# A change to a kernel

A Trainium2 kernel in raw Bass. Each change is traced through the code before it is run; then its result is given, and at the end why.

## The inputs

From the reference program:

~~~python
D_MODEL = 1024
BATCH = 1
SEQ = 256
DEPTH = 1
NORM_EPS = 1e-6
N_MOD = 6
MLA_HEADS = 8
MLA_Q_LORA = 768
MLA_KV_LORA = 256
MLA_NOPE = 64
MLA_ROPE = 32
MLA_QK = MLA_NOPE + MLA_ROPE
MLA_VDIM = 64
MLA_WIDTH = MLA_HEADS * MLA_VDIM
ROPE_THETA = 10000.0
ATTN_QBLOCK = 128
MOBA_HEADS = 8
MOBA_HDIM = 64
MOBA_WIDTH = MOBA_HEADS * MOBA_HDIM
MOBA_BLOCK = 256
MOBA_TOPK = 3
MOBA_QBLOCK = 32
D_MIX = MLA_WIDTH + MOBA_WIDTH
IN_WIDTHS = (MLA_Q_LORA, MLA_KV_LORA, MLA_ROPE, MOBA_WIDTH, MOBA_WIDTH, MOBA_WIDTH)
D_IN = sum(IN_WIDTHS)
REL_BUCKETS = 32
REL_MAX_DIST = 1024
PEER_NKEYS = 128
PEER_EXPERTS = PEER_NKEYS * PEER_NKEYS
PEER_HEADS = 8
PEER_TOPK = 16
PEER_DKEY = 128
PEER_HALF = PEER_DKEY // 2
PEER_TBLOCK = 128
kernel_name = "hymba_mla_moba_peer_adaln_layer"
_drawn_inputs = setup_inputs
def setup_inputs(seed: int = 0) -> dict:
    key = jax.random.key(seed)
    ks = jax.random.split(key, 20)
    f32 = jnp.float32
    def nrm(k, shape, scale):
        return jax.random.normal(k, shape, f32) * scale
    def gain(k, shape):
        return 1.0 + 0.02 * jax.random.normal(k, shape, f32)
    L, D = DEPTH, D_MODEL
    offset = jax.random.randint(ks[2], (BATCH, 1), 0, 1024, dtype=jnp.int32)
    return {
        "x": nrm(ks[0], (BATCH, SEQ, D), 1.0),
        "c": nrm(ks[1], (BATCH, D), 1.0),
        "positions": (jnp.arange(SEQ, dtype=jnp.int32)[None, :] + offset).astype(jnp.int32),
        "w_ada": nrm(ks[3], (L, D, N_MOD * D), 0.5 * D ** -0.5),
        "b_ada": nrm(ks[4], (L, N_MOD * D), 0.02),
        "g_mix": gain(ks[5], (L, D)),
        "w_in": nrm(ks[6], (L, D, D_IN), D ** -0.5),
        "g_qa": gain(ks[7], (L, MLA_Q_LORA)),
        "w_uq": nrm(ks[8], (L, MLA_Q_LORA, MLA_HEADS * MLA_QK), MLA_Q_LORA ** -0.5),
        "g_kva": gain(ks[9], (L, MLA_KV_LORA)),
        "w_ukv": nrm(ks[10], (L, MLA_KV_LORA, MLA_HEADS * (MLA_NOPE + MLA_VDIM)), MLA_KV_LORA ** -0.5),
        "rel_bias": nrm(ks[11], (REL_BUCKETS, MOBA_HEADS), 0.5),
        "w_out": nrm(ks[12], (L, D_MIX, D), D_MIX ** -0.5),
        "g_ffn": gain(ks[13], (L, D)),
        "w_pq": nrm(ks[14], (L, D, PEER_HEADS * PEER_DKEY), D ** -0.5),
        "peer_keys": nrm(ks[15], (L, PEER_HEADS, 2, PEER_NKEYS, PEER_HALF), PEER_HALF ** -0.5),
        "peer_u": nrm(ks[16], (L, PEER_EXPERTS, D), D ** -0.5),
        "peer_v": nrm(ks[17], (L, PEER_EXPERTS, D), PEER_HEADS ** -0.5),
        "g_final": gain(ks[18], (D,)),
    }
def setup_inputs(seed=0):
    import zlib
    import numpy as np
    out = dict(_drawn_inputs(seed))
    spreads = {}
    factors = {'b_ada': 3.813, 'g_mix': 8.0, 'g_qa': 8.0, 'g_kva': 8.0, 'g_ffn': 6.344, 'g_final': 2.914}
    for name, (base, spread) in spreads.items():
        noise = np.random.default_rng([zlib.crc32(name.encode()), seed]).standard_normal(out[name].shape)
        drawn = base * np.exp(spread * noise) if base else spread * noise
        out[name] = __import__('jax').numpy.asarray(drawn.astype(out[name].dtype))
    for name, factor in factors.items():
        out[name] = (out[name] * factor).astype(out[name].dtype)
    return out
~~~

## The kernel

This version passes the check below. Parts that the changes do not touch are left out, as marked.

~~~python
from contextlib import ExitStack
import numpy as np
import concourse.bass as bass
from concourse import mybir
F32 = mybir.dt.float32
F32R = mybir.dt.float32r
BF16 = mybir.dt.bfloat16
I32 = mybir.dt.int32
U32 = mybir.dt.uint32
ALU = mybir.AluOpType
ACT = mybir.ActivationFunctionType
AX = mybir.AxisListType
P = 128
T = 256
TT = T // P
D = 1024
KD = D // P
EPS = 1e-6
Q_LORA, KV_LORA = 768, 256
CQ, CKV = Q_LORA // P, KV_LORA // P
HEADS = 8
# ... lines 22 to 24 left out
PAIRS = HEADS // 2
NKEYS = 128
PH = 8
TOPK = 16
GT = 8
GROUPS = T // GT
# ... lines 31 to 36 left out
SH_A, SC_A, GT_A, SH_F, SC_F, GT_F = (KD * i for i in range(6))
ADA = 6 * KD
ADA_FIRST = 2 * KD
V_B, V_GMIX, V_GQA, V_GKVA, V_GFFN = 0, 48, 56, 62, 64
V_INV, V_SGN, V_EPS = 72, 73, 74
NVEC = 76
# ... lines 43 to 50 left out
TILES = ([("cq", i) for i in range(CQ)] + [("ckv", i) for i in range(CKV)] + [("kr", 0), ("kr", 1)]
         + [("mq", i) for i in range(PAIRS)] + [("mk", i) for i in range(PAIRS)]
         + [("mv", i) for i in range(TT)]
# ... lines 54 to 59 stand in the diff
    return TILES.index((kind, i))
def dve_reads(n):
    return sum(kind in DVE_READS for kind, _ in TILES[:n + 1])
def act_reads(n):
    return sum(kind in ACT_READS for kind, _ in TILES[:n + 1])
def build(nc, consts, vecs, c_row, positions, xT, w_ada, w_in, w_uq, w_ukv, rel, w_out, w_pq, keys, u_tab, v_tab,
          g_final, out):
    base = (nc.sbuf_base + 63) // 64 * 64
    def place(name, at, shape, dt=F32):
# ... lines 69 to 78 stand in the diff
    QR = place("QR", 2048, [P, HEADS, T])
    OT = place("OT", 4096, [P, KD, T])
    OTL = place("OTL", 4096, [P, KD, T], F32R)
    RT = place("RT", 4096, [P, 2, T])
    W_OP = place("W_OP", 6144, [P, KD + PH, D])
    W_OPL = place("W_OPL", 6144, [P, KD + PH, D], F32R)
    W_OPH = place("W_OPH", 28672, [P, 2, D], F32R)
    KEYS = place("KEYS", 24576, [P, PH, 2 * NKEYS])
    SC = place("SC", 28672, [P, TT * PH, 2, NKEYS])
# ... lines 88 to 96 left out
    AIU = place("AIU", 25600, [P, 2, TT * PH, TOPK], U32)
    AIF = place("AIF", 26112, [P, 2, TT * PH, TOPK])
    EQ = place("EQ", 26880, [P, 4, TOPK, TOPK])
    GSUM = place("GSUM", 27904, [P, TT * PH])
# ... lines 101 to 106 stand in the diff
    WH = place("WH", 34816, [P, 2, T], F32R)
    WL = place("WL", 35328, [P, 2, T], F32R)
    QM = place("QM", 36864, [P, HEADS, T])
    H2H = place("H2H", 36864, [P, KD, T], F32R)
    X1 = place("X1", 36864, [P, TT, D])
    KM = place("KM", 38912, [P, PAIRS, T])
    KN = place("KN", 39936, [P, PAIRS, T])
    H2L = place("H2L", 38912, [P, KD, T], F32R)
# ... lines 115 to 119 left out
    GTOK = place("GTOK", 40960, [P, TT * PH, TOPK])
    ITOK = place("ITOK", 41216, [P, 2, TT * PH, TOPK])
    RANKED = place("RANKED", 41728, [P, 3, T])
    J16 = place("J16", 42496, [P, TT, P], BF16)
    ID16 = place("ID16", 42624, [P, P], BF16)
# ... lines 125 to 130 stand in the diff
    HI = place("HI", 47104, [P, 2, D], F32R)
    OHJ = place("OHJ", 47104, [P, 2, GT, P])
    AWAY = place("AWAY", 49152, [P, 2, GT, P])
    SQ = place("SQ", 49152, [P, KD, T])
    PT = place("PT", 49152, [P, 2, 2, 2, P])
    LO = place("LO", 49152, [P, 2, D], F32R)
# ... lines 137 to 140 left out
    RSTD = place("RSTD", 51968, [P, T])
    CONST = place("CONST", 52224, [P, 512])
    IDENT, IOTA, MASK = CONST[:, 0:128], CONST[:, 128:256], CONST[:, 256:512]
    ONES = place("ONES", 52736, [P, P])
    VEC = place("VEC", 52864, [P, NVEC])
    MOD = place("MOD", 52952, [P, ADA])
    GAIN1 = place("GAIN1", 53000, [P, KD])
    GAIN2 = place("GAIN2", 53008, [P, KD])
    NMAX = place("NMAX", 53040, [P, 2, 2])
    SUM = place("SUM", 53048, [P, 2, 2])
    REC = place("REC", 53056, [P, 2, 2])
    SSQ = place("SSQ", 53064, [P, 3, TT])
    ANG = CQT
    with ExitStack() as ctx:
        PS = ctx.enter_context(nc.psum_tensor("PS", [P, 8, 512], F32))
# ... lines 156 to 172 stand in the diff
        s_y, s_x1, s_h2, s_h2h, s_h2l = (sem(n) for n in ("s_y", "s_x1", "s_h2", "s_h2h", "s_h2l"))
        s_q, s_qc, s_k, s_sc = (sem(n) for n in ("s_q", "s_qc", "s_k", "s_sc"))
        s_uh, s_ul, s_umm, s_gelu = (sem(n) for n in ("s_uh", "s_ul", "s_umm", "s_gelu"))
        s_tk, s_held, s_best, s_gexp, s_ranks, s_rt, s_ranked = (
            sem(n) for n in ("s_tk", "s_held", "s_best", "s_gexp", "s_ranks", "s_rt", "s_ranked"))
        s_diag, s_gtb, s_x1t, s_x1c, s_gtbc = (sem(n) for n in ("s_diag", "s_gtb", "s_x1t", "s_x1c", "s_gtbc"))
        s_z16, s_z, s_away, s_ohi, s_ohj, s_gmm, s_gated = (
            sem(n) for n in ("s_z16", "s_z", "s_away", "s_ohi", "s_ohj", "s_gmm", "s_gated"))
        s_vh, s_vl, s_vmm = sem("s_vh"), sem("s_vl"), sem("s_vmm")
        s_e1, s_e2, s_e3, s_e4, s_e5 = (sem(f"s_e{i}") for i in range(1, 6))
# ... lines 183 to 189 stand in the diff
            def load_ada(c):
                if c >= 4:
                    sp.wait_ge(s_ada, c - 3)
                sp.dma_start(RING[:, c % 4, :], w_ada[c]).then_inc(s_ring[c % 4], 16)
            def load_in(i):
                a, b = WIN_SPLIT[i], WIN_SPLIT[i + 1]
                sp.dma_start(W_IN[:, a:b].rearrange("p c k n -> p (c k n)"),
                             w_in[:, a * D:b * D]).then_inc(s_win[i], 16)
            for c in range(4):
                load_ada(c)
            sp.dma_start(XT[:], xT).then_inc(s_x, 16)
            sp.dma_start(VEC[:], vecs).then_inc(s_vec, 16)
            sp.dma_start(CONST[:], consts).then_inc(s_const, 16)
# ... lines 203 to 224 stand in the diff
                sp.dma_start(RING[:, j, :], u_tab[j]).then_inc(s_ring[j], 16)
            with sp.Fori(1, BLOCKS // 4) as i:
                for j in range(4):
                    sp.wait_ge(s_ul, i * 4 + j - 3)
                    sp.dma_start(RING[:, j, :], u_tab[bass.ds(i * 4 + j, 1)].rearrange("o p d -> (o p) d"))\
                      .then_inc(s_ring[j], 16)
            for j in range(4):
                sp.wait_ge(s_ul, BLOCKS - 3 + j)
                sp.dma_start(RING[:, j, :], v_tab[j]).then_inc(s_ring[j], 16)
            sp.wait_ge(s_umm, BLOCKS)
            sp.dma_start(GFB[:], g_final.partition_broadcast(P)).then_inc(s_gf, 16)
            with sp.Fori(1, BLOCKS // 4) as i:
                for j in range(4):
                    sp.wait_ge(s_vl, i * 4 + j - 3)
                    sp.dma_start(RING[:, j, :], v_tab[bass.ds(i * 4 + j, 1)].rearrange("o p d -> (o p) d"))\
                      .then_inc(s_ring[j], 16)
            for tt in range(TT):
                sp.wait_ge(s_e5, tt + 1)
                sp.dma_start(out[tt * P:(tt + 1) * P, :], EPI[:, tt, 0, :]).then_inc(s_out, 16)
            sp.wait_ge(s_out, 16 * TT)
        @block.gpsimd
        def _(pool):
            nc.gpsimd.memset(ONES[:], 1.0).then_inc(s_ones, 1)
            nc.gpsimd.memset(QM[:], 0.0).then_inc(s_zero, 1)
            pool.wait_ge(s_tile, 4)
# ... lines 250 to 252 left out
        def _(act):
            act.wait_ge(s_c, 16)
            nc.scalar.activation(SILU[:], SILU[:], ACT.Silu).then_inc(s_silu, 1)
# ... lines 256 to 278 stand in the diff
                    act.wait_ge(s_zero if kind == "mq" else s_zeroq, 1)
                    nc.scalar.copy(to[0:64, 2 * i, :], PS[0:64, bank, 0:T])
                    nc.scalar.copy(to[64:128, 2 * i + 1, :], PS[64:128, bank, 0:T]).then_inc(s_aread, 1)
                elif kind in ("mk", "kn"):
# ... lines 283 to 293 stand in the diff
                    act.wait_ge(s_y, c - 1)
                elif c >= KD + 2:
                    act.wait_ge(s_q, c - KD - 1)
                nc.scalar.copy(W_OPH[:, c % 2, :], W_OP[:, c, :]).then_inc(s_wh, 1)
            N = len(UNITS)
            for step in range(N + 3):
                if step < N:
# ... lines 301 to 305 left out
                    for j in range(2):
                        ins = nc.scalar.activation(PR[:, b, j, 0:W], S[:, b, j, 0:W], ACT.Exp,
                                                   bias=NMAX[:, b, j:j + 1], accum_out=SUM[:, b, j:j + 1])
# ... lines 309 to 318 left out
                if step >= 3:
# ... lines 320 to 323 left out
                    nc.scalar.copy(OT[64:128, g, qt * P:(qt + 1) * P], PS[64:128, b, P:2 * P]).then_inc(s_ot, 1)
                    if qt == TT - 1:
                        act.wait_ge(s_ot, u + 1)
                        nc.scalar.copy(OTH[:, g, :], OT[:, g, :]).then_inc(s_oth, 1)
                if step in (N, N + 1):
                    act.wait_ge(s_tile, len(TILES))
                    high(step - N)
            for d in range(KD):
# ... lines 332 to 349 stand in the diff
                    act.wait_ge(s_umm, at + j - 1)
                nc.scalar.copy(HI[:, j % 2, :], RING[:, j, :]).then_inc(s_uh, 1)
# ... lines 352 to 358 stand in the diff
                    u_step(j, i * 4)
            act.wait_ge(s_best, 1)
            nc.scalar.activation(GTOK[:], GTOK[:], ACT.Exp).then_inc(s_gexp, 1)
# ... lines 362 to 379 left out
            for b in range(4):
                act.wait_ge(s_x1t, b + 1)
                nc.scalar.copy(X1[:, b // 2, (b % 2) * 512:(b % 2 + 1) * 512], PS[:, b, :]).then_inc(s_x1c, 1)
# ... lines 383 to 390 left out
            def v_step(j, at, first=False):
                act.wait_ge(s_ring[j], at * 4 + ((ADA + BLOCKS) * 4 + 16))
# ... lines 393 to 396 left out
                nc.scalar.copy(HI[:, j % 2, :], RING[:, j, :]).then_inc(s_vh, 1)
# ... lines 398 to 406 left out
            for tt in range(TT):
                act.wait_ge(s_e2, tt + 1)
                nc.scalar.activation(EPI[:, tt, 0, :], EPI[:, tt, 1, :], ACT.Square,
                                     accum_out=SSQ[:, 0, tt:tt + 1]).then_inc(s_e3, 1)
            act.wait_ge(s_e3, TT)
            nc.scalar.activation(SSQ[:, 1, :], SSQ[:, 0, :], ACT.Sqrt, bias=VEC[:, V_EPS:V_EPS + 1],
                                 scale=1.0 / D).then_inc(s_e4, 1)
        @block.vector
        def _(dve):
            V = nc.vector
            done = [0]
            def step(ins):
# ... lines 419 to 438 stand in the diff
            step(V.tensor_scalar(ANG[:, 0, :], ANG[:, 1, :], VEC[:, V_INV:V_INV + 1], None, ALU.mult))
            step(V.tensor_scalar(ANG[:, 1, :], ANG[:, 0, :], 1.0 / TWO_PI, ROUND, ALU.mult, ALU.add))
            step(V.tensor_scalar(ANG[:, 1, :], ANG[:, 1, :], ROUND, None, ALU.subtract))
            for c in (C1, C2, C3):
                step(V.scalar_tensor_tensor(out=ANG[:, 0, :], in0=ANG[:, 1, :], scalar=-c, in1=ANG[:, 0, :],
                                            op0=ALU.mult, op1=ALU.add))
            step(V.tensor_scalar(ANG[:, 1, :], ANG[:, 0, :], PI_IN, -PI_IN, ALU.min, ALU.max))
# ... lines 446 to 463 stand in the diff
                dve.wait_ge(s_tile, n + 2)
                dve.wait_ge(s_rope, 1 + rotated[0])
                V.tensor_tensor(RT[:, 0, :], a, COS[:], ALU.mult).then_inc(s_dread, 1)
                V.tensor_tensor(RT[:, 1, :], b, SIN[:], ALU.mult).then_inc(s_dread, 1)
                dve.wait_ge(s_dread, dve_reads(n + 1))
                if i is None:
                    V.tensor_tensor(KR[:], RT[:, 0, :], RT[:, 1, :], ALU.add).then_inc(s_rope, 1)
                else:
                    for h in range(4):
                        r = slice(32 * h, 32 * h + 32)
# ... lines 474 to 509 stand in the diff
                V.tensor_tensor(W_OPL[:, c, :], W_OP[:, c, :], W_OPH[:, c % 2, :].bitcast(F32), ALU.subtract)\
                 .then_inc(s_wl, 1)
            def attention_low(g):
                dve.wait_ge(s_oth, g + 1)
                V.tensor_tensor(OTL[:, g, :], OT[:, g, :], OTH[:, g, :].bitcast(F32), ALU.subtract).then_inc(s_otl, 1)
# ... lines 515 to 520 stand in the diff
                    W = P * (qt + 1)
                    dve.wait_ge(s_s, u + 1)
                    if u >= 2:
                        dve.wait_ge(s_p, u - 1)
                    if g == PAIRS and qt == 0:
                        dve.wait_ge(s_bias, 16)
                        V.tensor_tensor(BT[:], BT[:], MASK.unsqueeze(1).broadcast_to([P, HEADS, T]), ALU.add)\
                         .then_inc(s_mask, 1)
                        dve.wait_ge(s_mask, 1)
                    if g < PAIRS:
                        V.scalar_tensor_tensor(out=S[:, b, :, 0:W],
# ... lines 532 to 534 left out
                                               op0=ALU.mult, op1=ALU.add).then_inc(s_sm, 1)
                    else:
                        h = 2 * (g - PAIRS)
                        V.scalar_tensor_tensor(out=S[:, b, :, 0:W],
                                               in0=PS[:, 4 + b, 0:2 * W].rearrange("p (j k) -> p j k", j=2),
                                               scalar=MOBA_SCALE, in1=BT[:, h:h + 2, T - W:T],
                                               op0=ALU.mult, op1=ALU.add).then_inc(s_sm, 1)
                    dve.wait_ge(s_sm, u + 1)
                    V.tensor_reduce(NMAX[:, b, :], S[:, b, :, 0:W], AX.X, ALU.max, negate=True).then_inc(s_nm, 1)
                if at >= 1:
                    u, b = at - 1, (at - 1) % 2
                    W = P * (UNITS[u][1] + 1)
                    dve.wait_ge(s_p, u + 1)
                    step(V.reciprocal(REC[:, b, :], SUM[:, b, :]))
# ... lines 549 to 554 stand in the diff
            low_part(1)
            for d in range(KD):
                dve.wait_ge(s_y, d + 1)
                V.scalar_tensor_tensor(out=XT[:, d, :], in0=PS[:, d % 4, 0:T],
# ... lines 559 to 568 stand in the diff
                dve.wait_ge(s_uh, at + j + 1)
                V.tensor_tensor(LO[:, j % 2, :], RING[:, j, :], HI[:, j % 2, :].bitcast(F32), ALU.subtract)\
                 .then_inc(s_ul, 1)
# ... lines 572 to 578 stand in the diff
                    ins.then_inc(s_tk, 1)
                    count[0] += 1
                def settled(steps):
# ... lines 582 to 587 stand in the diff
                    if n % 2 == 0:
                        settled(1)
# ... lines 590 to 689 left out
            def onehot_j(j, g):
# ... lines 691 to 693 left out
                V.scalar_tensor_tensor(out=OHJ[:, j], in0=PS[:, 2 * j:2 * j + 2, :].rearrange("p b (t i) -> p (b t) i", i=P),
                                       scalar=0.0, in1=RANKED[:, 0, bass.ds(g * GT, GT)].unsqueeze(2).broadcast_to([P, GT, P]),
                                       op0=ALU.is_equal, op1=ALU.mult).then_inc(s_ohj, 1)
# ... lines 697 to 712 left out
            def v_low(j, at):
# ... lines 714 to 716 left out
                V.tensor_tensor(WL[:, j % 2, :], AG[:, bass.ds(at + j, 1), :].rearrange("p o t -> p (o t)"),
                                WH[:, j % 2, :].bitcast(F32), ALU.subtract).then_inc(s_e1, 1)
# ... lines 719 to 724 left out
            for tt in range(TT):
                step(V.tensor_tensor(EPI[:, tt, 0, :], PS[:, 2 * tt:2 * tt + 2, :].rearrange("p a b -> p (a b)"), GTB[:],
                                     ALU.mult))
                V.tensor_tensor(EPI[:, tt, 1, :], EPI[:, tt, 0, :], X1[:, tt, :], ALU.add).then_inc(s_e2, 1)
# ... lines 729 to 731 left out
            for tt in range(TT):
                V.scalar_tensor_tensor(out=EPI[:, tt, 0, :], in0=EPI[:, tt, 1, :], scalar=SSQ[:, 2, tt:tt + 1],
                                       in1=GFB[:], op0=ALU.mult, op1=ALU.mult).then_inc(s_e5, 1)
        @block.tensor
        def _(pe):
            mm = nc.tensor.matmul
            def sum_squares(bank, first, count):
                for k in range(count):
                    ins = mm(PS[:, bank, 0:T], ONES[:], SQ[:, first + k, :], start=(k == 0), stop=(k == count - 1))
                ins.then_inc(s_ssq, 1)
# ... lines 742 to 781 stand in the diff
                    sum_squares(5, CQ, CKV)
            N = len(UNITS)
            pe.wait_ge(s_aread, act_reads(len(TILES) - 1))
            pe.wait_ge(s_rope, 4)
# ... lines 786 to 825 left out
            def in_parts(o, c, hi_ready, hi, lo_ready, lo):
                wh = W_OPH[:, c % 2, :].rearrange("p (k n) -> p k n", k=KD)
                wl = W_OPL[:, c, :].rearrange("p (k n) -> p k n", k=KD)
# ... lines 829 to 833 left out
                for k in range(KD):
                    if c % KD == 0:
                        pe.wait_ge(lo_ready, k + 1)
                    mm(o, wh[:, k, :], lo[:, k, :], start=False, stop=False)
                pe.wait_ge(s_wl, c + 1)
# ... lines 839 to 851 stand in the diff
                    pe.wait_ge(s_qc, h - 3)
                in_parts(PS[:, h % 4, 0:T], KD + h, s_h2h, H2H, s_h2l, H2L).then_inc(s_q, 1)
            pe.wait_ge(s_keys, 16)
            pe.wait_ge(s_root, 4)
            for n in range(TT * PH):
                tt, h = n // PH, n % PH
                pe.wait_ge(s_qc, h + 1 if tt == 0 else PH)
                if n >= 4:
                    pe.wait_ge(s_sc, n - 3)
                mm(PS[:, 4 + n % 4, 0:T], QP[:, h, tt * P:(tt + 1) * P], KEYS[:, h, :], start=True, stop=True).then_inc(s_k, 1)
            pe.wait_ge(s_h2l, KD)
            def u_block(j, at, first=False):
# ... lines 864 to 866 left out
                hi = HI[:, j % 2, :].rearrange("p (k e) -> p k e", k=KD)
                lo = LO[:, j % 2, :].rearrange("p (k e) -> p k e", k=KD)
# ... lines 869 to 924 left out
            for tt in range(TT):
                first, last = tt * GROUPS // TT, (tt + 1) * GROUPS // TT
# ... lines 927 to 964 left out
def kernel(x, c, positions, w_ada, b_ada, g_mix, w_in, g_qa, w_uq, g_kva, w_ukv, rel_bias, w_out, g_ffn, w_pq,
# ... lines 966 to 969 left out
    A = np.asarray
# ... lines 971 to 983 left out
    for at, v in ((V_B, A(b_ada)[0]), (V_GMIX, A(g_mix)[0]), (V_GQA, A(g_qa)[0]),
                  (V_GKVA, A(g_kva)[0]), (V_GFFN, A(g_ffn)[0])):
# ... lines 986 to 1005 left out
    kn = A(w_ukv)[0][:, (heads + np.arange(64)).ravel()]
# ... lines 1007 to 1010 left out
    rel = f(A(rel_bias)[t5_bucket(distance)].transpose(0, 2, 1))
# ... lines 1012 to 1031 left out
~~~

## The check

Each version is built for the chip and then run in the instruction-level simulator with its race detector on. The run must end, and the outputs must be finite and agree with the reference within bounds. A version can fail by a data race, a semaphore race, a deadlock, NaN or inf, wrong values, a read of memory that it has not written, or a refusal by the build. The simulator fills memory that was never written with NaN and refuses most reads of bytes that still belong to an earlier tile.

## Change 1, to the kernel above

~~~diff
--- before.py
+++ after.py
@@ -54,6 +54,17 @@
          + [("qn", i) for i in range(PAIRS)] + [("qr", i) for i in range(4)]
          + [("kn", i) for i in range(PAIRS)] + [("v", i) for i in range(TT)])
 Z_TILES = TILES.index(("qn", 0))
+Z_CHUNKS, UQ_CHUNKS = 22, 8
+CHUNKS = Z_CHUNKS + UQ_CHUNKS + 2
+def last_chunk(n):
+    kind, i = TILES[n]
+    if kind == "mv":
+        return Z_CHUNKS - 1
+    if kind in ("qn", "qr"):
+        return Z_CHUNKS + i + (PAIRS if kind == "qr" else 0)
+    if kind in ("kn", "v"):
+        return CHUNKS - 2 + (kind == "v")
+    return n
 DVE_READS = ("cq", "ckv", "kr", "qr")
 ACT_READS = ("mq", "mk", "mv", "qn", "kn", "v")
 def tile_no(kind, i=0):
@@ -69,10 +80,13 @@
         return nc.alloc_sbuf_tensor_at(name, shape, dt, offset=base + 4 * at)
     AG = place("AG", 0, [P, BLOCKS, T])
     W_IN = place("W_IN", 0, [P, 22, KD, P])
-    W_MV = W_IN[:, 18:22].rearrange("p c k n -> p (c k n)").rearrange("p (k n) -> p k n", k=KD)
     W_UQ = place("W_UQ", 22528, [P, 8, CQ, P])
-    W_UKV = place("W_UKV", 28672, [P, 4, CKV, P])
-    W_UV = place("W_UV", 29696, [P, CKV, 512])
+    W_UKV = place("W_UKV", 28672, [P, 2, D])
+    W_INL = place("W_INL", 0, [P, Z_CHUNKS, D], F32R)
+    W_UQL = place("W_UQL", 22528, [P, UQ_CHUNKS, CQ * P], F32R)
+    W_UKVL = place("W_UKVL", 28672, [P, 2, D], F32R)
+    CQH = place("CQH", 6144, [P, CQ + CKV, T], F32R)
+    RSTD2 = place("RSTD2", 31744, [P, T])
     SILU = place("SILU", 30720, [P, D])
     BT = place("BT", 22528, [P, HEADS, T])
     QN = place("QN", 0, [P, HEADS, T])
@@ -101,6 +115,7 @@
     GREC = place("GREC", 27920, [P, TT * PH])
     XT = place("XT", 32768, [P, KD, T])
     HT = place("HT", 34816, [P, KD, T])
+    HTL = place("HTL", 34816, [P, KD, T], F32R)
     OTH = place("OTH", 34816, [P, KD, T], F32R)
     OHI = place("OHI", 34816, [P, 2, GT, P])
     DIAG = place("DIAG", 34816, [P, KD, P])
@@ -125,6 +140,10 @@
     ONE16 = place("ONE16", 42688, [P, P], BF16)
     NI16 = place("NI16", 42752, [P, P], BF16)
     RING = place("RING", 43008, [P, 4, D])
+    HTH = place("HTH", 43008, [P, KD, T], F32R)
+    WZH = place("WZH", 45056, [P, 2, D], F32R)
+    WUH = place("WUH", 49152, [P, 2, D], F32R)
+    CQL = place("CQL", 47104, [P, CQ + CKV, T], F32R)
     CQT = place("CQT", 47104, [P, CQ + CKV, T])
     S = place("S", 47104, [P, 2, 2, T])
     PR = place("PR", 48128, [P, 2, 2, T])
@@ -156,17 +175,18 @@
         def sem(name):
             return ctx.enter_context(nc.semaphore(name))
         s_const, s_vec, s_pos, s_x, s_bias = (sem(n) for n in ("s_const", "s_vec", "s_pos", "s_x", "s_bias"))
-        s_win = [sem(f"s_win{i}") for i in range(5)]
+        s_win = [sem(f"s_win{i}") for i in range(6)]
         s_wuq, s_wukv, s_wout, s_wpq, s_keys = (sem(n) for n in ("s_wuq", "s_wukv", "s_wout", "s_wpq", "s_keys"))
         s_ring = [sem(f"s_ring{j}") for j in range(4)]
         s_gf, s_out = sem("s_gf"), sem("s_out")
         s_ones, s_zero, s_zeroq = sem("s_ones"), sem("s_zero"), sem("s_zeroq")
         s_c, s_silu = sem("s_c"), sem("s_silu")
         s_sq, s_ssq, s_root, s_rstd = sem("s_sq"), sem("s_ssq"), sem("s_root"), sem("s_rstd")
-        s_ada, s_modc, s_h = sem("s_ada"), sem("s_modc"), sem("s_h")
+        s_ada, s_xn, s_gain, s_h = sem("s_ada"), sem("s_xn"), sem("s_gain"), sem("s_h")
         s_ang, s_trig = sem("s_ang"), sem("s_trig")
+        s_zh, s_zl, s_mv, s_hh, s_hl = (sem(n) for n in ("s_zh", "s_zl", "s_mv", "s_hh", "s_hl"))
         s_tile, s_dread, s_aread = sem("s_tile"), sem("s_dread"), sem("s_aread")
-        s_lat, s_rope, s_mask = sem("s_lat"), sem("s_rope"), sem("s_mask")
+        s_lat, s_lath, s_latl, s_rope, s_mask = (sem(n) for n in ("s_lat", "s_lath", "s_latl", "s_rope", "s_mask"))
         s_s, s_sm, s_nm, s_p, s_pn, s_t, s_pt, s_o, s_ot = (
             sem(n) for n in ("s_s", "s_sm", "s_nm", "s_p", "s_pn", "s_t", "s_pt", "s_o", "s_ot"))
         s_oth, s_otl, s_wh, s_wl = (sem(n) for n in ("s_oth", "s_otl", "s_wh", "s_wl"))
@@ -183,7 +203,7 @@
         s_d = sem("s_d")
         block = ctx.enter_context(nc.Block())
         UNITS = [(g, qt) for g in range(2 * PAIRS) for qt in range(TT)]
-        WIN_SPLIT = [0, 6, 10, 14, 18, 22]
+        WIN_SPLIT = [0, 2, 6, 10, 14, 18, 22]
         @block.sync
         def _(sp):
             sp.dma_start(SILU[:], c_row.partition_broadcast(P)).then_inc(s_c, 16)
@@ -203,22 +223,19 @@
             sp.dma_start(ANG[:, 0, :].bitcast(I32), positions.partition_broadcast(P)).then_inc(s_pos, 16)
             for c in range(4, ADA_FIRST):
                 load_ada(c)
-            load_in(0)
-            load_in(1)
-            for c in range(ADA_FIRST, ADA_FIRST + 4):
-                load_ada(c)
-            for i in range(2, 5):
+            for i in range(6):
                 load_in(i)
             sp.dma_start(W_UQ[:], w_uq).then_inc(s_wuq, 16)
-            sp.dma_start(W_UKV[:], w_ukv[:, 0:1024]).then_inc(s_wukv, 16)
-            sp.dma_start(W_UV[:], w_ukv[:, 1024:2048]).then_inc(s_wukv, 16)
-            for c in range(ADA_FIRST + 4, ADA):
+            sp.dma_start(W_UKV[:].rearrange("p c n -> p (c n)"), w_ukv).then_inc(s_wukv, 16)
+            sp.wait_ge(s_tile, Z_TILES)
+            for c in range(ADA_FIRST, ADA_FIRST + 12):
                 load_ada(c)
-            sp.wait_ge(s_tile, Z_TILES)
+            sp.wait_ge(s_tile, len(TILES))
+            sp.dma_start(BT[:], rel).then_inc(s_bias, 16)
             sp.dma_start(W_OP[:, 0:KD].rearrange("p c n -> p (c n)"), w_out).then_inc(s_wout, 16)
+            for c in range(ADA_FIRST + 12, ADA):
+                load_ada(c)
             sp.dma_start(W_OP[:, KD:].rearrange("p c n -> p (c n)"), w_pq).then_inc(s_wpq, 16)
-            sp.wait_ge(s_tile, tile_no("qr", 3) + 1)
-            sp.dma_start(BT[:], rel).then_inc(s_bias, 16)
             sp.dma_start(KEYS[:], keys).then_inc(s_keys, 16)
             for j in range(4):
                 sp.wait_ge(s_ada, ADA - 3 + j)
@@ -256,23 +273,52 @@
             act.wait_ge(s_x, 16)
             for k in range(KD):
                 nc.scalar.activation(SQ[:, k, :], XT[:, k, :], ACT.Square).then_inc(s_sq, 1)
-            def root(n, width, bank):
+            def root(n, width, bank, to):
                 act.wait_ge(s_ssq, n + 1)
-                nc.scalar.activation(RSTD[:], PS[:, bank, 0:T], ACT.Sqrt, bias=VEC[:, V_EPS:V_EPS + 1],
+                nc.scalar.activation(to[:], PS[:, bank, 0:T], ACT.Sqrt, bias=VEC[:, V_EPS:V_EPS + 1],
                                      scale=1.0 / width).then_inc(s_root, 1)
+            act.wait_ge(s_vec, 16)
+            root(0, D, 5, RSTD)
+            def z_high(c):
+                if c < Z_CHUNKS:
+                    if c < 2:
+                        act.wait_ge(s_ada, ADA_FIRST)
+                    act.wait_ge(s_win[[c < b for b in WIN_SPLIT[1:]].index(True)], 16)
+                    src, to = W_IN[:, c].rearrange("p k n -> p (k n)"), WZH[:, c % 2, :]
+                elif c < CHUNKS - 2:
+                    act.wait_ge(s_ssq, 3)
+                    act.wait_ge(s_wuq, 16)
+                    src, to = W_UQ[:, c - Z_CHUNKS].rearrange("p k n -> p (k n)"), WUH[:, c % 2, 0:CQ * P]
+                else:
+                    act.wait_ge(s_wukv, 16)
+                    src, to = W_UKV[:, c - CHUNKS + 2, :], WUH[:, c % 2, :]
+                if Z_CHUNKS - 4 <= c - 2 < Z_CHUNKS - 1:
+                    act.wait_ge(s_mv, c - 2 - (Z_CHUNKS - 4) + 1)
+                elif c >= 2:
+                    act.wait_ge(s_tile, [last_chunk(n) for n in range(len(TILES))].index(c - 2) + 1
+                                if c - 2 != Z_CHUNKS - 1 else Z_TILES)
+                nc.scalar.copy(to, src).then_inc(s_zh, 1)
+            def latent_high(k):
+                act.wait_ge(s_lat, k + 1)
+                nc.scalar.copy(CQH[:, k, :], CQT[:, k, :]).then_inc(s_lath, 1)
+            z_high(0)
+            act.wait_ge(s_gain, 1)
+            act.wait_ge(s_xn, KD)
+            for k in range(KD):
+                nc.scalar.activation(HTH[:, k, :], HT[:, k, :], ACT.Identity, scale=GAIN1[:, k:k + 1],
+                                     bias=MOD[:, SH_A + k:SH_A + k + 1]).then_inc(s_hh, 1)
+            z_high(1)
             act.wait_ge(s_ang, 1)
             nc.scalar.activation(SIN[:], ANG[:, 1, :], ACT.Sin).then_inc(s_trig, 1)
             nc.scalar.activation(COS[:], ANG[:, 2, :], ACT.Sin).then_inc(s_trig, 1)
-            act.wait_ge(s_vec, 16)
-            root(0, D, 5)
             for n, (kind, i) in enumerate(TILES):
                 bank = n % 4
+                for c in range(last_chunk(n - 1) + 3 if n else 2, min(last_chunk(n) + 3, CHUNKS)):
+                    z_high(c)
                 if kind in ACT_READS:
                     act.wait_ge(s_tile, n + 1)
                 if kind in ("cq", "ckv"):
                     act.wait_ge(s_dread, n + 1)
-                    if n == 0:
-                        act.wait_ge(s_ssq, 1)
                     nc.scalar.activation(SQ[:, n, :], CQT[:, n, :], ACT.Square).then_inc(s_sq, 1)
                 elif kind in ("mq", "qn"):
                     to = QM if kind == "mq" else QN
@@ -283,11 +329,16 @@
                     nc.scalar.copy((KM if kind == "mk" else KN)[:, i, :], PS[:, bank, 0:T]).then_inc(s_aread, 1)
                 elif kind in ACT_READS:
                     nc.scalar.copy((VM if kind == "mv" else VN)[:, i, :], PS[:, bank, :]).then_inc(s_aread, 1)
-                if (kind, i) == ("ckv", CKV - 1):
-                    act.wait_ge(s_h, 2 * KD)
-                    root(1, Q_LORA, 4)
-                    act.wait_ge(s_lat, CQ)
-                    root(2, KV_LORA, 5)
+                if n == 9:
+                    act.wait_ge(s_xn, KD)
+                    root(1, Q_LORA, 4, RSTD)
+                    root(2, KV_LORA, 5, RSTD2)
+                if n == 14:
+                    for k in range(CQ):
+                        latent_high(k)
+                if n == 16:
+                    for k in range(CQ, CQ + CKV):
+                        latent_high(k)
             def high(c):
                 act.wait_ge(s_wout if c < KD else s_wpq, 16)
                 if 2 <= c < KD + 2:
@@ -332,18 +383,16 @@
                 high(d + 2)
                 act.wait_ge(s_x1, d + 1)
                 nc.scalar.activation(SQ[:, d, :], XT[:, d, :], ACT.Square).then_inc(s_sq, 1)
-            root(3, D, 4)
+            root(3, D, 4, RSTD)
             for k in range(KD):
                 act.wait_ge(s_h2, k + 1)
-                nc.scalar.copy(H2H[:, k, :], HT[:, k, :]).then_inc(s_h2h, 1)
+                nc.scalar.activation(H2H[:, k, :], HT[:, k, :], ACT.Identity, bias=MOD[:, SH_F + k:SH_F + k + 1])\
+                  .then_inc(s_h2h, 1)
             for h in range(PH):
                 act.wait_ge(s_q, h + 1)
                 if h < PH - 2:
                     high(KD + 2 + h)
                 nc.scalar.copy(QP[:, h, :], PS[:, h % 4, 0:T]).then_inc(s_qc, 1)
-            for n in range(TT * PH):
-                act.wait_ge(s_k, n + 1)
-                nc.scalar.copy(SC[:, n].rearrange("p a b -> p (a b)"), PS[:, 4 + n % 4, 0:T]).then_inc(s_sc, 1)
             def u_step(j, at, first=False):
                 act.wait_ge(s_ring[j], at * 4 + (ADA * 4 + 16))
                 if not first or j >= 2:
@@ -352,7 +401,12 @@
                 if not first or j >= 2:
                     nc.scalar.activation(AG[:, bass.ds(at + j - 2, 1), :].rearrange("p o t -> p (o t)"),
                                          PS[:, (j + 2) % 4, 0:T], ACT.Gelu).then_inc(s_gelu, 1)
-            for j in range(4):
+            u_step(0, 0, first=True)
+            u_step(1, 0, first=True)
+            for n in range(TT * PH):
+                act.wait_ge(s_k, n + 1)
+                nc.scalar.copy(SC[:, n].rearrange("p a b -> p (a b)"), PS[:, 4 + n % 4, 0:T]).then_inc(s_sc, 1)
+            for j in (2, 3):
                 u_step(j, 0, first=True)
             with act.Fori(1, 24) as i:
                 for j in range(4):
@@ -419,20 +473,46 @@
                 ins.then_inc(s_d, 1)
                 done[0] += 1
                 dve.wait_ge(s_d, done[0])
-            def modulated(gain, shift, n, to):
-                dve.wait_ge(s_root, n)
-                step(V.reciprocal(RSTD[:], RSTD[:]))
-                for k in range(KD):
-                    step(V.tensor_tensor(HT[:, k, :], XT[:, k, :], RSTD[:], ALU.mult))
-                    V.tensor_scalar(HT[:, k, :], HT[:, k, :], gain[:, k:k + 1], MOD[:, shift + k:shift + k + 1],
-                                    ALU.mult, ALU.add).then_inc(to, 1)
             def ada(c):
                 dve.wait_ge(s_ring[c % 4], 16 * (c // 4 + 1))
                 w = RING[:, c % 4, :]
                 V.tensor_tensor_reduce(w, w, SILU[:], 1.0, 0.0, ALU.mult, ALU.add, MOD[:, c:c + 1]).then_inc(s_ada, 1)
             dve.wait_ge(s_silu, 1)
-            for c in range(8):
+            for c in range(12):
                 ada(c)
+            dve.wait_ge(s_root, 1)
+            step(V.reciprocal(RSTD[:], RSTD[:]))
+            for k in range(KD):
+                V.tensor_tensor(HT[:, k, :], XT[:, k, :], RSTD[:], ALU.mult).then_inc(s_xn, 1)
+            for c in range(12, ADA_FIRST):
+                ada(c)
+            dve.wait_ge(s_ada, ADA_FIRST)
+            step(V.tensor_tensor(MOD[:, 0:ADA_FIRST], MOD[:, 0:ADA_FIRST], VEC[:, V_B:V_B + ADA_FIRST], ALU.add))
+            V.scalar_tensor_tensor(out=GAIN1[:], in0=MOD[:, SC_A:SC_A + KD], scalar=1.0,
+                                   in1=VEC[:, V_GMIX:V_GMIX + KD], op0=ALU.add, op1=ALU.mult).then_inc(s_gain, 1)
+            dve.wait_ge(s_gain, 1)
+            dve.wait_ge(s_xn, KD)
+            def z_low(c):
+                dve.wait_ge(s_zh, c + 1)
+                if c < Z_CHUNKS:
+                    a, h, to = W_IN[:, c].rearrange("p k n -> p (k n)"), WZH[:, c % 2, :], W_INL[:, c, :]
+                elif c < CHUNKS - 2:
+                    a, h, to = (W_UQ[:, c - Z_CHUNKS].rearrange("p k n -> p (k n)"), WUH[:, c % 2, 0:CQ * P],
+                                W_UQL[:, c - Z_CHUNKS, :])
+                else:
+                    a, h, to = W_UKV[:, c - CHUNKS + 2, :], WUH[:, c % 2, :], W_UKVL[:, c - CHUNKS + 2, :]
+                V.tensor_tensor(to, a, h.bitcast(F32), ALU.subtract).then_inc(s_zl, 1)
+            for k in range(KD + 1):
+                if k < KD:
+                    dve.wait_ge(s_hh, k + 1)
+                    V.tensor_scalar(HT[:, k, :], HT[:, k, :], GAIN1[:, k:k + 1], MOD[:, SH_A + k:SH_A + k + 1],
+                                    ALU.mult, ALU.add).then_inc(s_h, 1)
+                if k >= 1:
+                    dve.wait_ge(s_h, k)
+                    V.tensor_tensor(HTL[:, k - 1, :], HT[:, k - 1, :], HTH[:, k - 1, :].bitcast(F32), ALU.subtract)\
+                     .then_inc(s_hl, 1)
+            z_low(0)
+            z_low(1)
             dve.wait_ge(s_vec, 16)
             dve.wait_ge(s_pos, 16)
             step(V.tensor_copy(ANG[:, 1, :], ANG[:, 0, :].bitcast(I32)))
@@ -446,18 +526,10 @@
             step(V.scalar_tensor_tensor(out=ANG[:, 2, :], in0=ANG[:, 1, :], scalar=-1.0, in1=ANG[:, 1, :],
                                         op0=ALU.mult, op1=ALU.max))
             V.tensor_scalar(ANG[:, 2, :], ANG[:, 2, :], -1.0, HALF_PI, ALU.mult, ALU.add).then_inc(s_ang, 1)
-            for c in range(8, ADA_FIRST):
-                ada(c)
-            dve.wait_ge(s_ada, ADA_FIRST)
-            step(V.tensor_tensor(MOD[:, 0:ADA_FIRST], MOD[:, 0:ADA_FIRST], VEC[:, V_B:V_B + ADA_FIRST], ALU.add))
-            step(V.scalar_tensor_tensor(out=GAIN1[:], in0=MOD[:, SC_A:SC_A + KD], scalar=1.0,
-                                        in1=VEC[:, V_GMIX:V_GMIX + KD], op0=ALU.add, op1=ALU.mult))
-            modulated(GAIN1, SH_A, 1, s_h)
             dve.wait_ge(s_trig, 2)
             V.tensor_scalar(SIN[:], SIN[:], VEC[:, V_SGN:V_SGN + 1], None, ALU.mult).then_inc(s_rope, 1)
             dve.wait_ge(s_rope, 1)
             dve.wait_ge(s_const, 16)
-            nc.vector.sem_inc(s_h, KD)
             rotated = [0]
             def rotate(n, i):
                 a, b = PS[:, n % 4, 0:T], PS[:, (n + 1) % 4, 0:T]
@@ -474,36 +546,40 @@
                         ins = V.tensor_tensor(QR[r, 4 * i + h, :], RT[r, 0, :], RT[r, 1, :], ALU.add)
                     ins.then_inc(s_rope, 1)
                 rotated[0] += 1
-            def latent(first, count, gain):
-                step(V.reciprocal(RSTD[:], RSTD[:]))
-                for i in range(count):
-                    V.scalar_tensor_tensor(out=CQT[:, first + i, :], in0=CQT[:, first + i, :],
-                                           scalar=VEC[:, gain + i:gain + i + 1], in1=RSTD[:],
-                                           op0=ALU.mult, op1=ALU.mult).then_inc(s_lat, 1)
+            def latent(k):
+                gain, rstd = (V_GQA + k, RSTD) if k < CQ else (V_GKVA + k - CQ, RSTD2)
+                V.scalar_tensor_tensor(out=CQT[:, k, :], in0=CQT[:, k, :], scalar=VEC[:, gain:gain + 1], in1=rstd[:],
+                                       op0=ALU.mult, op1=ALU.mult).then_inc(s_lat, 1)
+            def latent_low(k):
+                dve.wait_ge(s_lath, k + 1)
+                V.tensor_tensor(CQL[:, k, :], CQT[:, k, :], CQH[:, k, :].bitcast(F32), ALU.subtract).then_inc(s_latl, 1)
+            LATENTS = {11: (0, 1, 2), 12: (3, 4, 5), 14: (6, 7)}
+            LATENT_LOWS = {15: (0, 1, 2), 16: (3, 4, 5), 17: (6, 7)}
             for n, (kind, i) in enumerate(TILES):
                 if kind in ("cq", "ckv"):
                     dve.wait_ge(s_tile, n + 1)
                     V.tensor_copy(CQT[:, n, :], PS[:, n % 4, 0:T]).then_inc(s_dread, 1)
-                    if (kind, i) == ("ckv", CKV - 1):
-                        dve.wait_ge(s_root, 2)
-                        dve.wait_ge(s_dread, n + 1)
-                        latent(0, CQ, V_GQA)
-                        dve.wait_ge(s_root, 3)
-                        latent(CQ, CKV, V_GKVA)
                 elif kind == "kr" and i == 0:
                     rotate(n, None)
-                    for c in range(ADA_FIRST, ADA):
-                        ada(c)
                 elif kind == "qr" and i % 2 == 0:
                     if i == 0:
                         dve.wait_ge(s_zeroq, 2)
                     rotate(n, i // 2)
-            dve.wait_ge(s_ada, ADA)
-            V.tensor_tensor(MOD[:, ADA_FIRST:ADA], MOD[:, ADA_FIRST:ADA],
-                            VEC[:, V_B + ADA_FIRST:V_B + ADA], ALU.add).then_inc(s_modc, 1)
-            dve.wait_ge(s_modc, 1)
-            step(V.scalar_tensor_tensor(out=GAIN2[:], in0=MOD[:, SC_F:SC_F + KD], scalar=1.0,
-                                        in1=VEC[:, V_GFFN:V_GFFN + KD], op0=ALU.add, op1=ALU.mult))
+                for c in range(last_chunk(n - 1) + 3 if n else 2, min(last_chunk(n) + 3, CHUNKS)):
+                    z_low(c)
+                if n == 10:
+                    dve.wait_ge(s_root, 2)
+                    step(V.reciprocal(RSTD[:], RSTD[:]))
+                if n == 13:
+                    dve.wait_ge(s_root, 3)
+                    step(V.reciprocal(RSTD2[:], RSTD2[:]))
+                for k in LATENTS.get(n, ()):
+                    latent(k)
+                for k in LATENT_LOWS.get(n, ()):
+                    latent_low(k)
+                if n >= Z_TILES:
+                    ada(n - Z_TILES + ADA_FIRST)
+            made = ADA_FIRST + len(TILES) - Z_TILES
             N = len(UNITS)
             def low_part(c):
                 dve.wait_ge(s_wh, c + 1)
@@ -515,6 +591,8 @@
             for at in range(N + 1):
                 if at >= 6 and at % 2 == 0:
                     attention_low(at // 2 - 3)
+                if made + at < ADA:
+                    ada(made + at)
                 if at < N:
                     u, b = at, at % 2
                     g, qt = UNITS[u]
@@ -549,6 +627,13 @@
                     for j in range(2):
                         ins = V.tensor_scalar(PR[:, b, j, 0:W], PR[:, b, j, 0:W], REC[:, b, j:j + 1], None, ALU.mult)
                     ins.then_inc(s_pn, 1)
+            for c in range(made + N + 1, ADA):
+                ada(c)
+            dve.wait_ge(s_ada, ADA)
+            step(V.tensor_tensor(MOD[:, ADA_FIRST:ADA], MOD[:, ADA_FIRST:ADA],
+                                 VEC[:, V_B + ADA_FIRST:V_B + ADA], ALU.add))
+            step(V.scalar_tensor_tensor(out=GAIN2[:], in0=MOD[:, SC_F:SC_F + KD], scalar=1.0,
+                                        in1=VEC[:, V_GFFN:V_GFFN + KD], op0=ALU.add, op1=ALU.mult))
             attention_low(2 * PAIRS - 2)
             low_part(0)
             attention_low(2 * PAIRS - 1)
@@ -559,10 +644,15 @@
                                        scalar=MOD[:, GT_A + d:GT_A + d + 1], in1=XT[:, d, :],
                                        op0=ALU.mult, op1=ALU.add).then_inc(s_x1, 1)
                 low_part(d + 2)
-            modulated(GAIN2, SH_F, 4, s_h2)
+            dve.wait_ge(s_root, 4)
+            step(V.reciprocal(RSTD[:], RSTD[:]))
+            for k in range(KD):
+                V.scalar_tensor_tensor(out=HT[:, k, :], in0=XT[:, k, :], scalar=GAIN2[:, k:k + 1], in1=RSTD[:],
+                                       op0=ALU.mult, op1=ALU.mult).then_inc(s_h2, 1)
             for k in range(KD):
                 dve.wait_ge(s_h2h, k + 1)
-                V.tensor_tensor(H2L[:, k, :], HT[:, k, :], H2H[:, k, :].bitcast(F32), ALU.subtract).then_inc(s_h2l, 1)
+                V.scalar_tensor_tensor(out=H2L[:, k, :], in0=HT[:, k, :], scalar=MOD[:, SH_F + k:SH_F + k + 1],
+                                       in1=H2H[:, k, :].bitcast(F32), op0=ALU.add, op1=ALU.subtract).then_inc(s_h2l, 1)
             for h in range(PH - 2):
                 low_part(KD + 2 + h)
             def low(j, at):
@@ -572,7 +662,6 @@
             PAIR = range(2)
             HALVES = [(a, p) for a in PAIR for p in range(2)]
             STEPS = 37
-            dve.wait_ge(s_sc, TT * PH)
             with dve.Fori(0, TT * PH // 2) as w:
                 count = [0]
                 def ranked(ins):
@@ -582,6 +671,7 @@
                     dve.wait_ge(s_tk, w * STEPS + (count[0] - steps))
                     V.sem_inc(s_held, 1)
                 low(0, w * 8)
+                dve.wait_ge(s_sc, TT * PH)
                 for a in PAIR:
                     ranked(V.tensor_copy(WK[:, a], SC[:, bass.ds(w * 2 + a, 1)].rearrange("p o a b -> p (o a) b")))
                 for n, (a, p) in enumerate(HALVES):
@@ -742,40 +832,69 @@
             pe.wait_ge(s_ones, 1)
             pe.wait_ge(s_sq, KD)
             sum_squares(5, 0, KD)
-            W_OF = {"cq": 0, "ckv": 6, "kr": 8, "mq": 10, "mk": 14}
+            def stationary_in_parts(o, c, wh, wl, hi, lo, count):
+                pe.wait_ge(s_zh, c + 1)
+                if c == Z_CHUNKS:
+                    pe.wait_ge(s_lath, CQ + CKV)
+                for k in range(count):
+                    if c == 0:
+                        pe.wait_ge(s_hh, k + 1)
+                    mm(o, wh[:, k, :], hi[:, k, :], start=(k == 0), stop=False)
+                if c == Z_CHUNKS:
+                    pe.wait_ge(s_latl, CQ + CKV)
+                for k in range(count):
+                    if c == 0:
+                        pe.wait_ge(s_hl, k + 1)
+                    mm(o, wh[:, k, :], lo[:, k, :], start=False, stop=False)
+                pe.wait_ge(s_zl, c + 1)
+                for k in range(count):
+                    ins = mm(o, wl[:, k, :], hi[:, k, :], start=False, stop=(k == count - 1))
+                return ins
+            def moving_in_parts(o, c, wh, wl, hi, lo, tt, at, count, first, last):
+                t = slice(tt * P, (tt + 1) * P)
+                pe.wait_ge(s_zh, c + 1)
+                for k in range(count):
+                    w = wh[:, k * 512:(k + 1) * 512]
+                    mm(o, hi[:, at + k, t], w, start=(first and k == 0), stop=False)
+                    mm(o, lo[:, at + k, t], w, start=False, stop=False)
+                pe.wait_ge(s_zl, c + 1)
+                for k in range(count):
+                    ins = mm(o, hi[:, at + k, t], wl[:, k * 512:(k + 1) * 512], start=False, stop=(last and k == count - 1))
+                return ins
             for n, (kind, i) in enumerate(TILES):
                 bank = n % 4
-                if n >= 4:
-                    if TILES[n - 4][0] in DVE_READS:
-                        pe.wait_ge(s_dread, dve_reads(n - 4))
-                    if TILES[n - 4][0] in ACT_READS:
-                        pe.wait_ge(s_aread, act_reads(n - 4))
-                if kind in W_OF:
-                    c = W_OF[kind] + i
-                    pe.wait_ge(s_win[[c < b for b in WIN_SPLIT[1:]].index(True)], 16)
-                    for k in range(KD):
-                        if n == 0:
-                            pe.wait_ge(s_h, k + 1)
-                        ins = mm(PS[:, bank, 0:T], W_IN[:, c, k, :], HT[:, k, :], start=(k == 0), stop=(k == KD - 1))
-                elif kind == "mv":
-                    pe.wait_ge(s_win[4], 16)
-                    for k in range(KD):
-                        ins = mm(PS[:, bank, :], HT[:, k, i * P:(i + 1) * P], W_MV[:, k, :], start=(k == 0), stop=(k == KD - 1))
-                elif kind in ("qn", "qr"):
-                    pe.wait_ge(s_wuq, 16)
-                    pe.wait_ge(s_lat, CQ)
-                    c = i + (PAIRS if kind == "qr" else 0)
-                    for k in range(CQ):
-                        ins = mm(PS[:, bank, 0:T], W_UQ[:, c, k, :], CQT[:, k, :], start=(k == 0), stop=(k == CQ - 1))
+                for m in ((n - 4, n - 3) if (kind, i) == ("mv", 0) else (n - 4,) if n >= 4 else ()):
+                    if TILES[m][0] in DVE_READS:
+                        pe.wait_ge(s_dread, dve_reads(m))
+                    if TILES[m][0] in ACT_READS:
+                        pe.wait_ge(s_aread, act_reads(m))
+                c, o = last_chunk(n), PS[:, bank, 0:T]
+                if kind in ("qn", "qr"):
+                    wh = WUH[:, c % 2, 0:CQ * P].rearrange("p (k n) -> p k n", k=CQ)
+                    wl = W_UQL[:, c - Z_CHUNKS, :].rearrange("p (k n) -> p k n", k=CQ)
+                    ins = stationary_in_parts(o, c, wh, wl, CQH[:, 0:CQ], CQL[:, 0:CQ], CQ)
                 elif kind == "kn":
-                    pe.wait_ge(s_wukv, 32)
-                    pe.wait_ge(s_lat, CQ + CKV)
-                    for k in range(CKV):
-                        ins = mm(PS[:, bank, 0:T], W_UKV[:, i, k, :], CQT[:, CQ + k, :], start=(k == 0), stop=(k == CKV - 1))
-                else:
-                    for k in range(CKV):
-                        ins = mm(PS[:, bank, :], CQT[:, CQ + k, i * P:(i + 1) * P], W_UV[:, k, :], start=(k == 0), stop=(k == CKV - 1))
-                ins.then_inc(s_tile, 1)
+                    r = slice(i * CKV * P, (i + 1) * CKV * P)
+                    wh = WUH[:, c % 2, r].rearrange("p (k n) -> p k n", k=CKV)
+                    wl = W_UKVL[:, 0, r].rearrange("p (k n) -> p k n", k=CKV)
+                    ins = stationary_in_parts(o, c, wh, wl, CQH[:, CQ:], CQL[:, CQ:], CKV)
+                elif kind == "v":
+                    ins = moving_in_parts(PS[:, bank, :], c, WUH[:, c % 2, :], W_UKVL[:, 1, :], CQH, CQL, i, CQ, CKV, True, True)
+                elif kind == "mv" and i == 0:
+                    for q in range(4):
+                        for tt in range(TT):
+                            ins = moving_in_parts(PS[:, bank + tt, :], Z_CHUNKS - 4 + q, WZH[:, q % 2, :],
+                                                  W_INL[:, Z_CHUNKS - 4 + q, :], HTH, HTL, tt, 2 * q, 2, q == 0, q == 3)
+                            if q == 3:
+                                ins.then_inc(s_tile, 1)
+                        if q < 3:
+                            ins.then_inc(s_mv, 1)
+                elif kind != "mv":
+                    wh = WZH[:, c % 2, :].rearrange("p (k n) -> p k n", k=KD)
+                    wl = W_INL[:, c, :].rearrange("p (k n) -> p k n", k=KD)
+                    ins = stationary_in_parts(o, c, wh, wl, HTH, HTL, KD)
+                if kind != "mv":
+                    ins.then_inc(s_tile, 1)
                 if (kind, i) == ("kr", 0):
                     pe.wait_ge(s_sq, KD + CQ + CKV)
                     sum_squares(4, 0, CQ)
@@ -839,13 +958,20 @@
                 for k in range(KD):
                     ins = mm(o, wl[:, k, :], hi[:, k, :], start=False, stop=(k == KD - 1))
                 return ins
+            def square(k):
+                pe.wait_ge(s_sq, KD + CQ + CKV + k + 1)
+                ins = mm(PS[:, 4, 0:T], ONES[:], SQ[:, k, :], start=(k == 0), stop=(k == KD - 1))
+                if k == KD - 1:
+                    ins.then_inc(s_ssq, 1)
             pe.wait_ge(s_ot, N)
             for d in range(KD):
                 if d >= 4:
                     pe.wait_ge(s_x1, d - 3)
                 in_parts(PS[:, d % 4, 0:T], d, s_oth, OTH, s_otl, OTL).then_inc(s_y, 1)
-            pe.wait_ge(s_sq, KD + CQ + CKV + KD)
-            sum_squares(4, 0, KD)
+                if d >= 2:
+                    square(d - 2)
+            square(KD - 2)
+            square(KD - 1)
             pe.wait_ge(s_x1, KD)
             for h in range(PH):
                 if h >= 4:
~~~

### Trace

1. Hunks in order.
   - `last_chunk`, `Z_CHUNKS` 22, `CHUNKS` 32.
   - Places: `W_INL`, `W_UQL`, `W_UKVL`, `HTL`, `CQL` in place; `CQH` 6144, `HTH` 43008, `WZH` 45056, `WUH` 49152, `RSTD2` 31744.
   - Semaphores: `s_win` 6, `s_xn`, `s_gain`, `s_zh`, `s_zl`, `s_mv`, `s_hh`, `s_hl`, `s_lath`, `s_latl`; `s_modc` gone.
   - Sync queue: order of the ring, `W_IN`, `BT`, `W_OP` loads.
   - Scalar: `root(..., to)`, `z_high`, `latent_high`, H2H with bias, two `u_step` calls ahead of the SC copies.
   - Vector: `modulated` removed, `z_low`, `latent`, `latent_low`, `ada` spread out, `s_sc` wait inside the Fori.
   - Tensor: hi/lo matmuls, mv over banks 2 and 3, `square(k)` interleaved.

2. Tile numbers: cq 0-5, ckv 6-7, kr 8-9, mq 10-13, mk 14-17, mv 18-19, qn 20-23, qr 24-27, kn 28-31, v 32-33. `Z_TILES` = 20. Chunks: 0-17 one per tile, 18-21 mv, 22-29 qn/qr, 30 kn, 31 v.

3. Does HTH/WZH overwrite live ring data? The ring is 43008..47104: HTH takes slots 0-1, WZH slots 2-3. `z_high(0)` waits `s_ada` 16, and HTH waits `s_gain`, which follows `dve.wait_ge(s_ada, ADA_FIRST)`. The next ring load, c=16, waits `s_tile` 20. Tensor has by then waited `s_zl` 22 (at the mv tiles) and `s_hl` 8 (at tile 0), so Tensor and Vector reads are over. Closed.

4. VEC: the Vector add of `VEC[:, V_B...]` now sits above `dve.wait_ge(s_vec, 16)`. Is it unordered with the DMA? Vector first waits `s_root` 1, and Scalar executes `act.wait_ge(s_vec, 16)` before `root(0, D, 5, RSTD)`. The order comes through Scalar. XT comes the same way, through `s_x`.

5. HT: Vector writes x*rstd with `s_xn`. Scalar waits `s_xn` 8 and writes HTH[k]. Vector waits `s_hh` k+1, rewrites HT[k], waits `s_h` k, then writes HTL[k-1]. Tensor waits `s_hh` and `s_hl` per k. Each same-engine read-after-write has a semaphore, as the Trainium skill's Vector engine page requires. GAIN1 is covered by `s_gain`.

6. `z_high`/`z_low` trips.
   - n=0: range(2, 3), c=2, waits `s_tile` 1; tile 0 needs zh 1 and zl 1, besides `s_hh` 8 and `s_hl` 8.
   - n=8: Vector rotates before `z_low(10)` and waits `s_tile` 10; tile 9 needs zl 10, and `z_low(9)` was issued at n=7. No cycle.
   - n=18: c=20..23. c=20,21,22 wait `s_mv` 1,2,3; c=23 waits `s_tile` 20. Tensor q=0 uses chunk 18 (issued at n=16), q=1 chunk 19, q=2 chunk 20 once `s_mv` 1 freed slot 0, q=3 chunk 21. It drains.
   - n=24: rotate waits `s_tile` 26; tile 25 is chunk 27, `z_low(27)` at n=23. n=26: tile 27 is chunk 29, `z_low(29)` at n=25.
   - n=27: c=31, the last; `s_zh` and `s_zl` end at 32.

7. mv: the removed `W_MV` laid chunks 18-21 out as (k n), k=8, n=512, so chunk 18+q holds k=2q and 2q+1. `at=2*q`, `count=2`, `k*512` agree. `start` is only at q=0, k=0, once per bank (2 and 3); `stop` only at q=3. The wait tuple (14, 15) covers both banks. `s_tile` gets 19 and 20 at q=3, and n=19 adds nothing.

8. kn and v: `W_UKV` [P,2,1024] receives the 2048 columns in one DMA; kn i uses i*256..+256, v uses k*512. `s_wukv` reaches 16, and the wait is 16. Shapes match the old W_UKV and W_UV.

9. Latents. CQH 6144..8192 lies on W_IN chunks 6-7. `latent_high(0)` waits `s_lat` 1, which comes after Vector waited `s_tile` 8, so those weights are finished. In-place CQT at n=11: the Square reads are over because `s_root` 2 needs `s_ssq` 2, which needs `s_sq` 16. The CQT copies are ordered by the `s_dread` wait in rotate at n=8. CQL over CQT waits `s_lath`. `root(1)` over RSTD waits `s_xn` 8. Vector n=17 needs `s_lath` 8, issued by Scalar at n=16. No cycle.

10. WUH against SQ, both at 49152: `z_high(22)` waits `s_ssq` 3, so every SQ read is done. RSTD2 at 31744..32000 is above SILU (ends 31744) and below XT (32768); whether an omitted place line uses those bytes is not printed.

11. QN/QR memset: Pool waits `s_tile` 4; the shown buffers cover chunks 0-3, all consumed. RT 4096 is chunk 4, consumed by `s_tile` 10.

12. Ring cycle during zone two: Sync loads c=16..27, then waits `s_tile` 34. Vector `ada(28)` at n=32 needs load 28. Does tile 33 need Vector later than n=32? Its last Vector needs are `z_low(31)` at n=27 and the n=26 rotate. Tiles 32 and 33 otherwise need Scalar reads of 28 and 29. No cycle. `made` = 30; attention does c=30..46, then range(47, 48). All 48 are covered. Ring count per slot is 12, so the u threshold ADA*4+16 = 208 still fits.

13. BT, W_OP and KEYS start after `s_tile` 34, past W_UQ, CQH and W_IN. W_OPH over W_UKVL: `high` waits `s_tile` 34. SILU stays live through attention at 30720..31744; SC reaches it only after `s_k`. Omitted buffers there cannot be checked.

14. `square`: bank 4, start at k=0, stop at k=7, while `in_parts` uses banks 0-3, so the zero regions of the Trainium skill's PSUM page do not meet. Square(0) needs `s_sq` 17, which needs `s_x1` 1 and high(2) with `s_y` 1; both precede d=2's completion. `s_root` 4 implies OTH reads are finished before HT at 34816 is written. H2L = HT + shift - H2H, with MOD completed by `step`.

15. `u_step(0)` and `u_step(1)` now write HI 47104..49152 before `s_k`. Does Tensor still read anything there? H2H, H2L and KEYS lie elsewhere; QP's place line is left out, so it is undecided by print. `low(0, 0)` writes LO at 49152, whose SQ reads ended before `s_root` 4. `u_step(2)` waits `s_umm` 1, which needs `s_ul` 1 from `low(0, 0)`, ahead of the `s_sc` wait. No deadlock.

16. Forecast: the traced cycles drain, counts match, and overlays are ordered. The riskiest new access is WZH/HTH over RING, closed by `act.wait_ge(s_ada, ADA_FIRST)` and `sp.wait_ge(s_tile, Z_TILES)`. The remaining doubt is the placement of omitted buffers (QP, bytes at 31744). A pass is expected.

Verdict before the run: it passes the check (chance of passing: 83 in 100).

### Result

The version passed the check.

## Why change 1 passed

A near version deadlocked:

~~~text
DeadlockException: Deadlock detected!
simulate(): machine quiescent with 21 timeline(s) still parked — deadlock:
  core 0 I-1313: parked on SemWait { wait: SyncWait { sync_type: semaphore, id: 140, ant_name: Some("s_hh"), wait_mode: sem_ge_imm, wait_value: Some(1), wait_reg: None }, receive_overhead_ns: 7 }
  core 0 I-184: parked on SemWait { wait: SyncWait { sync_type: semaphore, id: 142, ant_name: Some("s_tile"), wait_mode: sem_ge_imm, wait_value: Some(20), wait_reg: None }, receive_overhead_ns: 0 }
[cut]
~~~

From that version to this one:

~~~diff
--- before.py
+++ after.py
@@ -232,10 +232,9 @@
                 load_ada(c)
             sp.wait_ge(s_tile, len(TILES))
+            sp.dma_start(BT[:], rel).then_inc(s_bias, 16)
             sp.dma_start(W_OP[:, 0:KD].rearrange("p c n -> p (c n)"), w_out).then_inc(s_wout, 16)
             for c in range(ADA_FIRST + 12, ADA):
                 load_ada(c)
             sp.dma_start(W_OP[:, KD:].rearrange("p c n -> p (c n)"), w_pq).then_inc(s_wpq, 16)
-            sp.wait_ge(s_tile, tile_no("qr", 3) + 1)
-            sp.dma_start(BT[:], rel).then_inc(s_bias, 16)
             sp.dma_start(KEYS[:], keys).then_inc(s_keys, 16)
             for j in range(4):
@@ -281,7 +280,4 @@
             act.wait_ge(s_vec, 16)
             root(0, D, 5, RSTD)
-            act.wait_ge(s_ang, 1)
-            nc.scalar.activation(SIN[:], ANG[:, 1, :], ACT.Sin).then_inc(s_trig, 1)
-            nc.scalar.activation(COS[:], ANG[:, 2, :], ACT.Sin).then_inc(s_trig, 1)
             def z_high(c):
                 if c < Z_CHUNKS:
@@ -313,4 +309,7 @@
                                      bias=MOD[:, SH_A + k:SH_A + k + 1]).then_inc(s_hh, 1)
             z_high(1)
+            act.wait_ge(s_ang, 1)
+            nc.scalar.activation(SIN[:], ANG[:, 1, :], ACT.Sin).then_inc(s_trig, 1)
+            nc.scalar.activation(COS[:], ANG[:, 2, :], ACT.Sin).then_inc(s_trig, 1)
             for n, (kind, i) in enumerate(TILES):
                 bank = n % 4
~~~

Against the printed wait on `s_hh` it holds because Scalar converts the hidden state before it waits for the angles. A dangerous place is the handshake between `s_hh` and `s_ang`. On Vector, the loop with `dve.wait_ge(s_hh, k + 1)` stands before the angle chain that ends in `.then_inc(s_ang, 1)`. On Scalar, the activations with `.then_inc(s_hh, 1)` and `z_high(1)` stand before `act.wait_ge(s_ang, 1)`. Vector therefore gets its eight `s_hh` counts, then `s_zh` 1 and 2 for `z_low(0)` and `z_low(1)`, and goes on to raise `s_ang`.

The near version put `act.wait_ge(s_ang, 1)` and both Sin activations right after `root(0, D, 5, RSTD)`. Scalar then waited for `s_ang`, which Vector raises only after passing `s_hh` 1, and that increment stood behind Scalar's own wait. The message shows I-1313 parked on `s_hh` at 1 and I-184 on `s_tile` at 20; the latter matches `sp.wait_ge(s_tile, Z_TILES)`, a follower. The parked `s_ang` wait is not in the printed part, so that half comes from the code.

The rule, from the code: each engine's block runs in its written order, so a wait must not precede the increment its partner needs first.

The trace in hindsight. The forecast was right. Steps 6, 9, 12 and 15 tested several cycles and their counts recompute, but none tested the pair that the near version broke. Step 1 omits the move of the Sin activations, and step 5 follows `s_hh` without asking whether Scalar's wait on `s_ang` stands before it. Step 16 names the ring overlay as riskiest. The pass settles, for the simulator, the doubts of steps 10, 13 and 15, which rested on left-out place lines (bytes at 31744, buffers near SC, QP). A run on a chip was not run.

To carry over. When a change reorders two engines' programs around mutual handshakes, list for each moved wait the increments that stand behind it on its own engine, and check that the partner needs none of them before raising the awaited count.
